# A change to a kernel

A Trainium2 kernel in raw Bass. Each change is traced through the code before it is run; then its result is given, and at the end why.

## The inputs

From the reference program:

~~~python
D_MODEL = 1024
BATCH = 1
SEQ = 512
DEPTH = 2
N_EVEN = (DEPTH + 1) // 2
N_ODD = DEPTH // 2
NORM_EPS = 1e-6
D_FF = 4 * D_MODEL
LRU_WIDTH = D_MODEL // 2
LRU_BLOCKS = 8
LRU_BLOCK = LRU_WIDTH // LRU_BLOCKS
CONV_WIDTH = 4
LRU_C = 8.0
RWKV_WIDTH = D_MODEL // 2
RWKV_HEAD = 64
RWKV_HEADS = RWKV_WIDTH // RWKV_HEAD
DECAY_LORA = 64
AAA_LORA = 64
GATE_LORA = 128
RWKV_LN_EPS = 64e-5
RWKV_COLS = 3 * RWKV_WIDTH + DECAY_LORA + AAA_LORA + GATE_LORA
AB_IN = 2 * LRU_WIDTH + RWKV_COLS
RET_HEADS = 4
RET_QK = D_MODEL
RET_V = 2 * D_MODEL
RET_DK = RET_QK // RET_HEADS
RET_DV = RET_V // RET_HEADS
RET_CHUNK = 128
RET_EPS = 1e-6
ROPE_BASE = 10000.0
RET_IN = 2 * RET_QK + 2 * RET_V
kernel_name = "hybrid_rglru_rwkv7_retention_trunk"
~~~

The reference program's inputs, by name, type and shape:

~~~text
x: float32 [1, 512, 1024]
norm_mix_pre: float32 [2, 1024]
norm_mix_post: float32 [2, 1024]
norm_ffn_pre: float32 [2, 1024]
norm_ffn_post: float32 [2, 1024]
ffn_w_in: float32 [2, 1024, 4096]
ffn_w_out: float32 [2, 4096, 1024]
ab_w_in: float32 [1, 1024, 2816]
ab_w_out: float32 [1, 1024, 1024]
lru_conv_w: float32 [1, 4, 512]
lru_conv_b: float32 [1, 512]
lru_wa: float32 [1, 8, 64, 64]
lru_ba: float32 [1, 512]
lru_wx: float32 [1, 8, 64, 64]
lru_bx: float32 [1, 512]
lru_lambda: float32 [1, 512]
rwkv_mu: float32 [1, 1792]
rwkv_w0: float32 [1, 512]
rwkv_w2: float32 [1, 64, 512]
rwkv_a0: float32 [1, 512]
rwkv_a2: float32 [1, 64, 512]
rwkv_g2: float32 [1, 128, 512]
rwkv_k_k: float32 [1, 512]
rwkv_k_a: float32 [1, 512]
rwkv_r_k: float32 [1, 512]
rwkv_ln_w: float32 [1, 512]
rwkv_ln_b: float32 [1, 512]
ret_w_in: float32 [1, 1024, 6144]
ret_w_out: float32 [1, 2048, 1024]
~~~

## The kernel

This version passes the check below. Parts that the changes do not touch are left out, as marked.

~~~python
from contextlib import ExitStack
import numpy as np
import concourse.bass as bass
from concourse import mybir
F32 = mybir.dt.float32
F32R = mybir.dt.float32r
ALU = mybir.AluOpType
ACT = mybir.ActivationFunctionType
P = 128
D = 1024
T = 512
KT = D // P
TT = T // P
FF = 4 * D
EPS = 1e-6
C = 64
NCH = T // C
PAIRS = 4
LRU_C = 8.0
LN_EPS = 64e-5
EXP_HALF = float(np.exp(-0.5))
RET_HEADS = 4
RET_DV = 512
CHUNK = 2048
RING = 3
QUARTERS = 4
def in_chunk(pair):
    return 4 * pair if pair else 1
def out_chunk(pair):
    return 7 + 4 * pair if pair + 1 < PAIRS else 16
AG_CHUNKS = [in_chunk(pair) + 2 for pair in range(PAIRS)]
FFN0_CHUNK = 17
RET_CHUNK0 = FFN0_CHUNK + 8 * QUARTERS
RET_AT = [RET_CHUNK0 + c for c in (0, 6, 14, 22)]
RET_LAST = RET_HEADS - 1
FFN1_CHUNK = RET_CHUNK0 + 8 * RET_HEADS
ALL_CHUNKS = FFN1_CHUNK + 8 * QUARTERS
V_NORM = 0
V_MU_LORA = 2 * 4 * KT
V_LAM = V_MU_LORA + 2
V_MIX = V_LAM + PAIRS
V_ONE = V_MIX + 3 * PAIRS
NVEC = V_ONE + 1
P_W2A2, P_G2, P_WA, P_WX, P_VEC = 0, 128, 256, 320, 384
(Q_W0, Q_A0, Q_KK, Q_KA, Q_RK, Q_CW, _, _, _, Q_CB, Q_BA, Q_BX, Q_LNW,
 Q_LNB) = range(P_VEC, P_VEC + 14)
NPAIR = P_VEC + 14
K_EYE, K_EYE2, K_HEAD1, K_HEADS = 0, 128, 192, 194
K_D16T, K_D16, K_O, K_LT, K_LE = (322 + 64 * i for i in range(5))
K_RESET = 322 + 64 * 5
NCONST = K_RESET + T
R_COS, R_SIN, R_DECAY = 0, T, 2 * T
NRET = 2 * T + RET_HEADS * T
SERIES = {
    "low_rank_products": "lin_w lin_a lin_g",
    "key_norms": "kk_sum kk_spread rk_sum",
# ... lines 57 to 63 stand in the diff
    "head_squares": "ys yc_sq ln_root",
    "copied_by_act": "m2_s z_by_token m4_s m4_ts e4_s v_by_token dt_s x2_s po_s yz_s yx_s k_by_token t1z_s b_by_token w1_s",
    "lru_factors": "lru_r lru_i lru_tanh lru_a lru_root gelu",
    "summed_by_dve": "nn nt o nt_n m2_ts arb m4_i e2_s azk m8_i ark po_ts ipt ip2 t1x_s w2_s g_s q_s",
    "unit_added_by_pool": "nt_i e1",
    "key_vectors": "cumlog cumlog_before k_factor kk_floor k_new kd_ready kk_inv rd_ready rk_ready pc_ready kk_ready "
                   "z_ready b_plain b_ready bonus",
    "lru_steps": "lru_iu lru_scale lru_drive lru_h ya_ready",
    "head_outputs": "yc ln_inv yn y_affine y_bonus yb_ready",
}
SERIES_OF = {name: (group, k, len(names.split())) for group, names in SERIES.items()
             for k, name in enumerate(names.split())}
def constants():
    c = np.zeros((P, NCONST), np.float32)
    row, col = np.arange(P)[:, None] % C, np.arange(C)[None, :]
    c[:, K_EYE:K_EYE + P] = np.eye(P)
    c[:, K_EYE2:K_EYE2 + C] = row == col
    head = np.arange(P) // C
    c[:, K_HEAD1:K_HEAD1 + 2] = head[:, None] == np.arange(2)[None, :]
    c[:, K_HEADS:K_HEADS + P] = head[:, None] == head[None, :]
    for at, r, k in ((K_D16T, col, row), (K_D16, row, col)):
        c[:, at:at + C] = (r > k) & (r // 16 == k // 16)
    c[:, K_O:K_O + C] = (row > col) & (row // 16 != col // 16)
    c[:, K_LT:K_LT + C] = row < col
    c[:, K_LE:K_LE + C] = row <= col
    c[:, K_RESET:] = np.arange(T)[None, :] % C != 0
    r = np.zeros((P, NRET), np.float32)
    inv = (1.0 / (np.float32(10000.0) ** (np.arange(P, dtype=np.float32) / P))).astype(np.float32)
    ang = (inv[:, None] * np.arange(T, dtype=np.float32)[None, :]).astype(np.float32).astype(np.float64)
    r[:, R_COS:R_COS + T] = np.cos(ang)
    r[:, R_SIN:R_SIN + T] = np.sin(ang)
    rel = np.arange(T)[None, :] - np.arange(P)[:, None]
    for h in range(RET_HEADS):
        decay = np.exp(np.log1p(-2.0 ** (-5.0 - h)) * np.maximum(rel, 0)) / 16.0
        r[:, R_DECAY + h * T:R_DECAY + (h + 1) * T] = np.where(rel >= 0, decay, 0.0)
    return c, r
class Count:
    def __init__(self):
        self.n = [0] * 8
    def next(self, b):
        self.n[b] += 1
        return self.n[b]
    def now(self, b):
        return self.n[b]
def trunk_kernel(nc, x, weights, pairs, vectors, const, ret_const, last_gain, out):
    with ExitStack() as ctx:
        def sb(name, cols, dt=F32):
            return ctx.enter_context(nc.sbuf_tensor(name, [P] + (cols if isinstance(cols, list) else [cols]), dt))
        sems = {}
        def S(name):
            name = SERIES_OF.get(name, (name,))[0]
            if name not in sems:
                sems[name] = ctx.enter_context(nc.semaphore(name))
            return sems[name]
        def nth(name, n):
            if name not in SERIES_OF:
                return S(name), n
            _, place, size = SERIES_OF[name]
            return S(name), (n - 1) * size + place + 1
        h = sb("h", [KT, T])
        f_at = (nc.sbuf_base + 31) // 32 * 32
        f = sb("f", [KT, T])
        fT = nc.alloc_sbuf_tensor_at("fT", [P, TT, D], F32, offset=f_at)
        XH = sb("XH", [KT, T], F32R)
        XL = sb("XL", [KT, T], F32R)
        ring = (nc.sbuf_base + 31) // 32 * 32
        sb("ring", RING * 2 * CHUNK + 8)
        raw, WL, WH = [], [], []
        for i in range(RING):
            at = ring + i * 8 * CHUNK
            raw.append(nc.alloc_sbuf_tensor_at(f"raw{i}", [P, CHUNK], F32, offset=at))
            WL.append(nc.alloc_sbuf_tensor_at(f"WL{i}", [P, CHUNK], F32R, offset=at))
            WH.append(nc.alloc_sbuf_tensor_at(f"WH{i}", [P, CHUNK], F32R, offset=at + 4 * CHUNK))
        cst = sb("cst", NCONST)
        vec = sb("vec", NVEC)
        rB = sb("rB", T)
        small = sb("small", [4, TT])
        pre_root, pre_rstd, post_root, post_rstd = (small[:, i, :] for i in range(4))
        epsc = sb("epsc", 3)
        sp = sb("sp", [12, PAIRS])
        squares = sb("squares", [3, TT])
        ARENA = 88512
        start = nc.sbuf_base + (ring - nc.sbuf_base) % 2048
        sb("arena", (start - nc.sbuf_base + ARENA) // 4 + 8)
        class Place:
            def __init__(self, at=start):
                self.at = at
            def __call__(self, name, cols, dt=F32):
                cols = cols if isinstance(cols, list) else [cols]
                t = nc.alloc_sbuf_tensor_at(name, [P] + cols, dt, offset=self.at)
                self.at += (int(np.prod(cols)) * 4 + 31) // 32 * 32
                assert self.at <= start + ARENA, (name, self.at - start)
                return t
        norm = Place()
        sq, sums, hn = norm("sq", [KT, T]), norm("sums", [2, T]), norm("hn", [2, T])
# ... lines 159 to 173 stand in the diff
        kkm, kkroot, kkinv, lnroot, lninv, PC = (ab(n, 8) for n in
                                                 ("kkm", "kkroot", "kkinv", "lnroot", "lninv", "PC"))
        ffn = Place(NORM)
        AH, AL = ffn("AH", [KT, T], F32R), ffn("AL", [KT, T], F32R)
        relu, squared = ffn("relu", [2, T]), ffn("squared", [2, T])
        hT, gain_row = ffn("hT", [TT, D]), ffn("gain_row", D)
        uT = nc.alloc_sbuf_tensor_at("uT", [P, TT, D], F32, offset=start)
        gates = Place()
        sg, rt = gates("sg", [4, T]), gates("rt", [4, T])
        re = Place(NORM)
        qkH, qkL, qk, BH, BL, yv = ([] for _ in range(6))
        for i in range(2):
            at = re.at
            over = Place(at)
            qH, kH = over(f"qH{i}", [2, T], F32R), over(f"kH{i}", [2, T], F32R)
            qL, kL = over(f"qL{i}", [2, T], F32R), over(f"kL{i}", [2, T], F32R)
            over = Place(at + 16 * T)
            q, k = over(f"q{i}", [2, T]), over(f"k{i}", [2, T])
            qkH.append((qH, kH))
            qkL.append((qL, kL))
            qk.append((q, k))
            BH.append(re(f"BH{i}", [4, T], F32R))
            yv.append(nc.alloc_sbuf_tensor_at(f"yv{i}", [P, 4, T], F32, offset=re.at))
            BL.append(re(f"BL{i}", [4, T], F32R))
        VH = re("VH", [TT, T], F32R)
        VL = nc.alloc_sbuf_tensor_at("VL", [P, TT, T], F32R, offset=start + 16 * T)
        SC_AT, NSC = [0, 512, 896, 1152], 1280
        SH = re("SH", NSC, F32R)
        Sc = nc.alloc_sbuf_tensor_at("Sc", [P, NSC], F32, offset=re.at)
        SL = re("SL", NSC, F32R)
        rc = re("rc", NRET)
        ysq = hn
        twin = [ctx.enter_context(nc.psum_tensor(f"bank{2 * i}", [P, 2 * T], F32)) for i in range(4)]
        bank = [twin[i // 2][:, i % 2 * T:(i % 2 + 1) * T] for i in range(8)]
        eye = cst[:, K_EYE:K_EYE + P]
        eye2 = cst[:, K_EYE2:K_EYE2 + C]
        heads = cst[:, K_HEADS:K_HEADS + P]
        head1 = cst[:, K_HEAD1:K_HEAD1 + 2]
        ones1 = vec[:, NVEC - 1:NVEC]
        X = [(XH[:, kt, :], XL[:, kt, :]) for kt in range(KT)]
        A = [(AH[:, kt, :], AL[:, kt, :]) for kt in range(KT)]
        B = [[(BH[i][:, k, :], BL[i][:, k, :]) for k in range(4)] for i in range(2)]
        def chunked(t):
            return t[:].rearrange("p (c t) -> p c t", t=C)
        def table(k):
            return cst[:, k:k + C][:, None, :].to_broadcast([P, NCH, C])
        def gain(layer, kind, kt):
            i = V_NORM + (layer * 4 + kind) * KT + kt
            return vec[:, i:i + 1]
        def pv(q, pair):
            return pp[pair % 2][:, q:q + 1]
        def size(c):
            return CHUNK // 2 if c in AG_CHUNKS else CHUNK
        def first_half_hi(act, c):
            act.wait_ge(S(f"half_loaded{c}"), 16)
            nc.scalar.activation(WH[c][:, :CHUNK // 2], raw[c][:, :CHUNK // 2], ACT.Copy).then_inc(S("half_hi"), 1)
        def second_half_hi(act, c):
            act.wait_ge(S(f"raw_loaded{c}"), 16)
            nc.scalar.activation(WH[c][:, CHUNK // 2:], raw[c][:, CHUNK // 2:], ACT.Copy).then_inc(S("w_hi"), 1)
        def first_half_lo(dve, c):
            dve.wait_ge(S("half_hi"), c + 1)
# ... lines 235 to 257 left out
        def units(pe, use, banks, ws, xs, left=0, tile_ready=None, part=None):
# ... lines 259 to 348 left out
        def pre_sums_dve(dve, m):
            for i in range(3):
# ... lines 351 to 353 left out
                nc.vector.tensor_tensor(sum_a, sum_a if i else sq[:, 0, :], sq[:, 2 * i + 2, :],
                                        ALU.add).then_inc(S("hsq_sum_a"), 1)
        def pre_sums_pool(pool, m):
            for i in range(3):
# ... lines 358 to 360 left out
                nc.gpsimd.tensor_tensor(sum_b, sum_b if i else sq[:, 1, :], sq[:, 2 * i + 3, :],
                                        ALU.add).then_inc(S("hsq_sum_b"), 1)
# ... lines 363 to 365 left out
        def post_sum_pool(pool, m):
            for i in range(3):
# ... lines 368 to 370 left out
                nc.gpsimd.tensor_tensor(sum_a, sum_a if i else sq[:, 0, :], sq[:, 2 * i + 2, :],
                                        ALU.add).then_inc(S("fsq_sum_a"), 1)
        def post_sum_dve(dve, m, i):
# ... lines 374 to 376 left out
            nc.vector.tensor_tensor(sum_b, sum_b if i else sq[:, 1, :], sq[:, 2 * i + 3, :],
                                    ALU.add).then_inc(S("fsq_sum_b"), 1)
        def add_to_h(ops, kt):
            ops.tensor_tensor(h[:, kt, :], h[:, kt, :], hn[:, kt % 2, :],
                              ALU.add).then_inc(S("h_odd" if kt % 2 else "h_even"), 1)
# ... lines 382 to 400 left out
        def add_to_f(dve, use, b, m, first):
# ... lines 402 to 405 left out
            else:
                nc.vector.tensor_tensor(f[:, m, :], f[:, m, :], bank[b][:], ALU.add).then_inc(S(f"acc_free{b}"), 1)
# ... lines 408 to 458 left out
        def out_by_token_dve(dve, use, c, q):
            def part(x, t, n):
                return x[:, t, n * T:(n + 1) * T]
            def stored(t):
                dve.wait_ge(S("token_rstd"), t + 1)
                for n in range(2):
                    dve.wait_ge(S("token_term"), n * TT + t + 1)
                    nc.vector.scalar_tensor_tensor(part(hT, t, n), part(uT, t, n), post_rstd[:, t:t + 1], part(hT, t, n),
                                                   ALU.mult, ALU.add).then_inc(S("out_ready"), 1)
            for n, banks in enumerate(TOKEN_BANKS):
                split_lo(dve, c + 6 + 2 * n)
                for t, b in enumerate(banks):
# ... lines 471 to 474 left out
                    else:
                        nc.vector.tensor_tensor(part(fT, t, n), part(fT, t, n), bank[b][:],
                                                ALU.add).then_inc(S(f"acc_free{b}"), 1)
                    if q == QUARTERS - 1:
# ... lines 479 to 482 left out
                        if n:
                            dve.wait_ge(S("token_squares"), TT + t + 1)
                            nc.vector.tensor_tensor(squares[:, 2, t:t + 1], squares[:, 0, t:t + 1], squares[:, 1, t:t + 1],
                                                    ALU.add).then_inc(S("token_sum"), 1)
# ... lines 487 to 590 left out
        def in_unit(pe, use, name, pair, part=(0, KT)):
# ... lines 592 to 598 left out
        def in_evac(dve, use, name, pair):
# ... lines 600 to 605 left out
            dst = {"r": Ur[:, 1:], "k": Uk[:, 1:], "v": Uv[:, 1:], "ax": Uax[:, 3:], "ag": Uag[:]}[name]
# ... lines 607 to 627 left out
        def two_turned(pe, pr, lhsT, rhs, signal):
            for i, par, j in CH:
                rows, cols = ROWS[j], square(par, i)
                mm = pe.matmul(two_sums(pr, j, par, i), lhsT[rows, cols], rhs[rows, :, cols], start=True, stop=True)
            mm.then_inc(S(signal), 1)
# ... lines 633 to 641 left out
        def turned(pe, pr, lhsT, rhs, signal):
            for i, par, j in CH:
                rows, cols = ROWS[j], square(par, i)
                mm = pe.matmul(bank[2 * pr + j][ROWS[par], i * C:(i + 1) * C], lhsT[rows, cols], rhs[rows, cols],
                               start=True, stop=True)
            mm.then_inc(S(signal), 1)
# ... lines 648 to 652 left out
        def of_twin(pr, w=0):
            return twin[pr][:].rearrange("p (b x) -> p b x", b=2)[:, :, w * T // 2:(w + 1) * T // 2]
        def halves(t):
            return t[:].rearrange("p (b x) -> p b x", b=2)
        def blocks_of_twin(pr, w=0):
            return twin[pr][:].rearrange("p (b x t) -> p b x t", b=2, t=C)[:, :, w * NCH // 2:(w + 1) * NCH // 2, :]
        def blocks(t):
            return t[:].rearrange("p (b i t) -> p b i t", b=2, t=C)
        def by_parity(t):
            return t[:].rearrange("p (i b t) -> p b i t", b=2, t=C)
# ... lines 663 to 683 left out
        def out_units(pe, use, pair, ms=range(KT)):
# ... lines 685 to 696 left out
        def front_pe(pe, use, p):
            def need(*names):
                for name in names:
                    pe.wait_ge(*nth(name, p + 1))
# ... lines 701 to 703 left out
            def low_ranks():
                w = pp[p % 2]
                pe.wait_ge(S(f"pp_loaded{p % 2}"), 16 * (p // 2) + 16)
                pe.matmul(bank[3][:], w[0:C, P_W2A2:P_W2A2 + P], lora[0:C, :], start=True, stop=True).then_inc(S("lin_w"), 1)
                pe.matmul(bank[4][:], w[C:P, P_W2A2:P_W2A2 + P], lora[C:P, :], start=True, stop=True).then_inc(S("lin_a"), 1)
            if p == PAIRS:
# ... lines 710 to 714 left out
                head_sums(pe, 6, ARK, "y_var")
# ... lines 716 to 729 left out
            else:
# ... lines 731 to 735 left out
                head_sums(pe, 6, ARK, "y_var")
# ... lines 737 to 753 left out
            pe.matmul(bank[2][:], pp[p % 2][:, P_G2:P_G2 + P], gate_in[:], start=True, stop=True).then_inc(S("lin_g"), 1)
            in_unit(pe, use, "v", p)
            need("lru_in", "decay_rate", "iclr")
            pe.wait_ge(S("gate_blocks"), 4 * p + 4)
            pe.matmul(bank[3][:], BDa[:], lax[:], start=True, stop=True).then_inc(S("gate_r"), 1)
            pe.matmul(bank[4][:], BDx[:], lax[:], start=True, stop=True).then_inc(S("gate_i"), 1)
            in_unit(pe, use, "ag", p)
            if p in FILLED:
                out_units(pe, use, p - 1, range(4))
        def chunks_pe(pe, use, p):
            def need(*names):
                for name in names:
                    pe.wait_ge(*nth(name, p + 1))
            def between(n):
                if p in FILLED:
                    y, m, k = (p - 1) % 2, 4 + n // 2, n % 2
                    units(pe, use, [out_bank(m, p - 1)], [[wtile(out_chunk(p - 1), i, m * P, D) for i in range(2)]],
                          [(yH[y][:, i, :], yL[y][:, i, :]) for i in range(2)], part=(k, k + 1))
            need("z_ready", "b_ready", "kk_spread", "bonus")
            vectors_to_t(pe, 3, W[5], W[6], "azb", 0 if p in FILLED else 1)
            need("lru_i", "rd_ready")
            two_vectors_to_t(pe, 2, W[6], z_r, "azb_t")
            pe.wait_ge(S("acc_free1"), use.now(1))
            vectors_to_n(pe, 1, W[6], W[5], "azb_n")
            between(0)
            need("nn", "nt", "g_out", "lru_r")
            turned(pe, 1, W[0], W[1], "m2")
            need("o")
            turned(pe, 3, W[1], W[0], "m2_t")
            need("nt_n")
            by_token(pe, 1, W[5], "z_turned")
            between(1)
            need("m2_s", "m2_ts")
            turned(pe, 1, W[10], W[9], "m4")
            need("e1")
            two_turned(pe, 3, W[9], unit_squared, "e2")
            need("arb")
            two_vectors_to_t(pe, 2, W[7], z_r, "azk_t")
            need("m4_s", "m4_ts", "m4_i")
            turned(pe, 1, W[0], W[11], "m8")
            need("e2_s")
            turned(pe, 3, W[1], W[10], "e4")
            need("z_by_token")
            by_token(pe, 1, W[2], "v_turned")
            between(2)
            need("m8_i", "e4_s")
            turned(pe, 1, W[9], W[5], "e8")
            need("azk", "v_by_token")
            kept(pe, 1, W[8], Vt, "x2")
            need("dt_s")
            turned(pe, 3, W[2], O, "po")
            turned(pe, 1, O, W[2], "po_t")
            need("x2_s", "ark")
            two_turned(pe, 2, W[2], z_x, "yz")
            by_token(pe, 1, W[7], "k_turned")
            between(3)
            need("po_s", "po_ts")
            kept(pe, 6, W[0], W[1], "po2")
            need("yz_s", "ipt")
            kept(pe, 7, W[4], W[10], "t1z")
            need("yx_s")
            kept(pe, 2, W[4], W[11], "t1x")
# ... lines 816 to 829 stand in the diff
                rows = ROWS[par]
                for j in range(2):
                    cols = square(j, i)
                    if c < NCH - 1:
                        to = bank[1 + par][ROWS[j], i * C:(i + 1) * C]
                        pe.matmul(to, Bt[rows, cols], W[9][rows, cols], start=True, stop=False)
                        mm = pe.matmul(to, Kt[rows, cols], Vt[rows, cols], start=False, stop=(c == 0))
                if c == 0:
                    mm.then_inc(S("state_full"), 1)
                for j in range(2):
                    cols = square(j, i)
                    to = bank[6 + par][ROWS[j], i * C:(i + 1) * C]
                    pe.matmul(to, W[9][rows, cols], lax[rows, cols], start=True, stop=False)
                    mm = pe.matmul(to, Vt[rows, cols], ARK[rows, cols], start=False, stop=(c == 0))
                mm.then_inc(S("over_tokens"), 1)
            over_tokens(0)
            need("g_s")
            over_tokens(1)
            need("q_s")
            for c in range(1, NCH):
                i, par = c // 2, c % 2
                prev = slice((c - 1) * C, c * C)
                pe.wait_ge(S("over_tokens"), NCH * p + c + 1)
                pe.wait_ge(S("state"), (NCH - 1) * p + c)
                if c < NCH - 1:
                    for rows in ROWS:
                        mm = pe.matmul(bank[1 + par][rows, i * C:(i + 1) * C], W[11][rows, square(par, i)], W[3][rows, prev],
                                       start=False, stop=True)
                    mm.then_inc(S("state_full"), 1)
                for rows in ROWS:
                    mm = pe.matmul(bank[6 + par][rows, i * C:(i + 1) * C], W[3][rows, prev], W[10][rows, square(par, i)],
                                   start=False, stop=True)
                if c == 6 and p in FILLED:
                    mm.then_inc(S("chunk_left"), 1)
                if c < NCH - 1:
                    pe.wait_ge(S("over_tokens"), NCH * p + c + 1)
                    over_tokens(c + 1)
                if c in (3, 5):
                    between(6 + c // 4)
            mm.then_inc(S("y_heads"), 1)
        def front_act(act, use, p):
            def need(*names):
                for name in names:
                    act.wait_ge(*nth(name, p + 1))
            def was(*names):
                for name in names:
                    act.wait_ge(*nth(name, p))
            def evac(name, dst, b, ready, func=ACT.Copy, **kw):
                need(name)
                nc.scalar.activation(dst[:], bank[b][:], func, **kw).then_inc(S(ready), 1)
            if p:
                was("y_heads")
                nc.scalar.activation(by_parity(Zt), blocks_of_twin(3), ACT.Copy).then_inc(S("ys"), 1)
            if p < PAIRS:
                act.wait_ge(S(f"pp_loaded{p % 2}"), 16 * (p // 2) + 16)
                evac("lin_w", W[3], 3, "decay_rate", ACT.Sigmoid, bias=pv(Q_W0, p))
                evac("lin_a", W[4], 4, "iclr", ACT.Sigmoid, bias=pv(Q_A0, p))
            if p:
                was("yc")
                nc.scalar.activation(ARK[:], Vt[:], ACT.Square).then_inc(S("yc_sq"), 1)
# ... lines 890 to 901 left out
                if p:
                    need("k_mixed")
                    nc.scalar.activation(W[7][:], W[1][:], ACT.Square, scale=pv(Q_KK, p)).then_inc(S("kk_sq"), 1)
                need("kk_floor")
                nc.scalar.activation(kkroot[:], kkm[:], ACT.Sqrt).then_inc(S("kk_root"), 1)
                if p:
                    split_hi(act, 4 * p + 2)
            if p:
                was("yb_ready")
                nc.scalar.activation(yH[(p - 1) % 2][:, 1, :], Zt[:], ACT.Copy).then_inc(S("yb_hi"), 1)
            if p < PAIRS:
                split_hi(act, 4 * p + 3)
                if p:
                    was("yb_ready")
                evac("lin_g", gout, 2, "g_out")
                evac("gate_r", ARB, 3, "lru_r", ACT.Sigmoid, bias=pv(Q_BA, p))
                evac("gate_i", Bt, 4, "lru_i", ACT.Sigmoid, bias=pv(Q_BX, p))
                need("lru_r")
                nc.scalar.activation(Kt[:], ARB[:], ACT.Tanh, scale=sp[:, 10, p:p + 1]).then_inc(S("lru_tanh"), 1)
                need("lru_tanh")
                nc.scalar.activation(ARB[:], ARB[:], ACT.Exp, scale=sp[:, 11, p:p + 1]).then_inc(S("lru_a"), 1)
                nc.scalar.activation(Kt[:], Kt[:], ACT.Sqrt).then_inc(S("lru_root"), 1)
                need("lru_scale")
                nc.scalar.activation(Uag[:], Uag[:], ACT.Gelu_apprx_tanh).then_inc(S("gelu"), 1)
                if p in FILLED:
                    ya_high(act, p)
                    split_hi(act, 4 * p + 4)
        FILLED = range(1, LAST)
        def ya_high(act, p):
            act.wait_ge(*nth("ya_ready", p + 1))
            nc.scalar.activation(yH[p % 2][:, 0, :], Bt[:], ACT.Copy).then_inc(S("ya_hi"), 1)
        def chunks_act(act, use, p):
            def need(*names):
                for name in names:
                    act.wait_ge(*nth(name, p + 1))
            def evac(name, dst, pr, ready):
                need(name)
                nc.scalar.activation(halves(dst), of_twin(pr), ACT.Copy).then_inc(S(ready), 1)
            def evac_bank(name, dst, b, ready):
                need(name)
                nc.scalar.activation(dst[:], bank[b], ACT.Copy).then_inc(S(ready), 1)
            def evac_tokens(name, dst, b, ready):
                need(name)
                nc.scalar.activation(blocks(dst), by_parity(bank[b]), ACT.Copy).then_inc(S(ready), 1)
            evac("m2", W[9], 1, "m2_s")
            evac_tokens("z_turned", Zt, 1, "z_by_token")
            evac("m4", W[11], 1, "m4_s")
            need("e2")
            nc.scalar.activation(halves(W[0]), of_twin(3, 1), ACT.Copy).then_inc(S("m4_ts"), 1)
            need("azk_t")
            evac("e4", W[5], 3, "e4_s")
            evac_tokens("v_turned", Vt, 1, "v_by_token")
            evac("e8", W[2], 1, "dt_s")
            evac_bank("x2", X2, 1, "x2_s")
            evac("po", W[0], 3, "po_s")
            if p not in FILLED:
                ya_high(act, p)
            evac("yz", W[10], 2, "yz_s")
            nc.scalar.activation(halves(W[11]), of_twin(2, 1), ACT.Copy).then_inc(S("yx_s"), 1)
            need("ya_lo")
# ... lines 962 to 968 stand in the diff
        MIXES = {"k": (Uk, W[1], 1), "r": (Ur, W[0], 0), "v": (Uv, W[2], 2)}
        def shift_mix(dve, p, name):
            U, dst, k = MIXES[name]
            mu = V_MIX + k * PAIRS + p
            nc.vector.tensor_tensor(mixdiff[:], U[:, 0:T], U[:, 1:T + 1], ALU.subtract).then_inc(S(name + "_diff"), 1)
            dve.wait_ge(S(name + "_diff"), p + 1)
            nc.vector.scalar_tensor_tensor(dst[:], mixdiff[:], vec[:, mu:mu + 1], U[:, 1:T + 1], ALU.mult,
                                           ALU.add).then_inc(S(name + "_mixed"), 1)
        def front_dve(dve, use, p):
            def need(*names):
                for name in names:
                    dve.wait_ge(*nth(name, p + 1))
            def was(*names):
                for name in names:
                    dve.wait_ge(*nth(name, p))
            def conv():
                nc.vector.tensor_scalar(lax[:], Uax[:, 0:T], pv(Q_CW, p), pv(Q_CB, p), ALU.mult, ALU.add).then_inc(S("conv"), 1)
                for k in range(1, 4):
                    dve.wait_ge(S("conv"), 3 * p + k)
                    nc.vector.scalar_tensor_tensor(lax[:], Uax[:, k:k + T], pv(Q_CW + k, p), lax[:], ALU.mult,
                                                   ALU.add).then_inc(S("lru_in" if k == 3 else "conv"), 1)
            def normalized():
                was("ln_spread", "yc")
                nc.vector.tensor_tensor(O[:], Vt[:], bank[7][:], ALU.mult).then_inc(S("yn"), 1)
                was("yn")
                nc.vector.tensor_scalar(O[:], O[:], pv(Q_LNW, p - 1), pv(Q_LNB, p - 1), ALU.mult,
                                        ALU.add).then_inc(S("y_affine"), 1)
                was("y_affine", "bonus")
                nc.vector.tensor_tensor(O[:], O[:], bonus[:], ALU.add).then_inc(S("y_bonus"), 1)
                was("y_bonus", "g_out")
                nc.vector.tensor_tensor(Zt[:], O[:], gout[:], ALU.mult).then_inc(S("yb_ready"), 1)
            def yb_low():
                was("yb_ready", "yb_hi")
                nc.vector.tensor_tensor(yL[(p - 1) % 2][:, 1, :], Zt[:], yH[(p - 1) % 2][:, 1, :],
                                        ALU.subtract).then_inc(S("yb_lo"), 1)
            def head_centred():
                was("ys", "y_sum")
                nc.vector.scalar_tensor_tensor(Vt[:], bank[5][:], -1.0 / C, Zt[:], ALU.mult,
                                               ALU.add).then_inc(S("yc"), 1)
            def head_inverse():
                was("ln_root")
                nc.vector.reciprocal(lninv[:], lnroot[:]).then_inc(S("ln_inv"), 1)
            def adds(*ms):
                for m in ms:
                    add_to_f(dve, use, out_bank(m, p - 1), m, p == 1)
            if p == PAIRS:
                last = [out_bank(m, LAST - 1) for m in range(KT)]
                for m in range(KT):
                    add_to_f(dve, use, last[m], m, False)
                    if m == 0:
                        head_centred()
                    if m == 2:
                        head_inverse()
                    if m == 3:
                        normalized()
                        yb_low()
                return
            if p:
                head_centred()
            else:
# ... lines 1029 to 1031 left out
            nc.vector.tensor_tensor_scan(W[5][:], cst[:, K_RESET:K_RESET + T], W[3][:], 0.0, ALU.mult,
                                         ALU.add).then_inc(S("cumlog"), 1)
# ... lines 1034 to 1036 left out
            nc.vector.tensor_scalar(X2[:], W[4][:], -1.0, pv(Q_KA, p), ALU.add, ALU.mult).then_inc(S("k_factor"), 1)
# ... lines 1038 to 1045 left out
            nc.vector.scalar_tensor_tensor(X2[:], X2[:], 1.0, W[1][:], ALU.add, ALU.mult).then_inc(S("k_new"), 1)
# ... lines 1047 to 1056 left out
            nc.vector.tensor_tensor(Rd[:], W[0][:], W[8][:], ALU.mult).then_inc(S("rd_ready"), 1)
# ... lines 1058 to 1088 left out
            nc.vector.tensor_tensor(Bt[:], Bt[:], lax[:], ALU.mult).then_inc(S("lru_iu"), 1)
            in_evac(dve, use, "ag", p)
            need("lru_a", "lru_root")
            nc.vector.scalar_tensor_tensor(Kt[:], ARB[:], 1.0, Kt[:], ALU.add, ALU.mult).then_inc(S("lru_scale"), 1)
# ... lines 1093 to 1098 left out
                ya_out(dve, p)
                adds(3)
                ya_low(dve, p)
        def lru_drive(dve, p):
            dve.wait_ge(*nth("lru_scale", p + 1))
            dve.wait_ge(*nth("lru_iu", p + 1))
            nc.vector.tensor_tensor(Kt[:], Kt[:], Bt[:], ALU.mult).then_inc(S("lru_drive"), 1)
        def lru_scan(dve, p):
            dve.wait_ge(*nth("lru_drive", p + 1))
            nc.vector.tensor_tensor_scan(Bt[:], ARB[:], Kt[:], 0.0, ALU.mult, ALU.add).then_inc(S("lru_h"), 1)
        def ya_out(dve, p):
            dve.wait_ge(*nth("lru_h", p + 1))
            dve.wait_ge(*nth("gelu", p + 1))
            nc.vector.tensor_tensor(Bt[:], Bt[:], Uag[:], ALU.mult).then_inc(S("ya_ready"), 1)
        def ya_low(dve, p):
            dve.wait_ge(*nth("ya_hi", p + 1))
            nc.vector.tensor_tensor(yL[p % 2][:, 0, :], Bt[:], yH[p % 2][:, 0, :], ALU.subtract).then_inc(S("ya_lo"), 1)
        def chunks_dve(dve, use, p):
            def need(*names):
                for name in names:
                    dve.wait_ge(*nth(name, p + 1))
            def masked(dst, pr, k, name, ready, w=0):
                need(name)
                nc.vector.tensor_tensor(blocks(dst), blocks_of_twin(pr, w), table4(k), ALU.mult).then_inc(S(ready), 1)
            def unit_added(dst, pr, name, ready):
                need(name)
                nc.vector.tensor_tensor(blocks(dst), blocks_of_twin(pr), table4(K_EYE2), ALU.add).then_inc(S(ready), 1)
            def copied(dst, pr, name, ready):
                need(name)
                nc.vector.tensor_copy(halves(dst), of_twin(pr)).then_inc(S(ready), 1)
            def add(m):
                if p in FILLED:
                    add_to_f(dve, use, out_bank(m, p - 1), m, p == 1)
            masked(W[1], 3, K_D16, "azb", "nn")
            masked(W[0], 2, K_D16T, "azb_t", "nt")
            masked(O, 3, K_O, "azb", "o")
            need("azb_n")
            nc.vector.tensor_tensor(chunked(W[4]), chunked(bank[1]), table(K_D16T), ALU.mult).then_inc(S("nt_n"), 1)
            copied(W[10], 3, "m2_t", "m2_ts")
            need("lru_iu")
            masked(lax, 2, K_LE, "azb_t", "arb", 1)
            need("m4_s")
            unit_added(W[1], 1, "m4", "m4_i")
            need("m4_ts", "nt_i", "e2")
            nc.vector.tensor_tensor(blocks(W[10]), blocks_of_twin(3), blocks(W[3]), ALU.add).then_inc(S("e2_s"), 1)
            masked(W[8], 2, K_LT, "azk_t", "azk")
            add(4)
            unit_added(W[9], 1, "m8", "m8_i")
            masked(ARK, 2, K_LE, "azk_t", "ark", 1)
            if p in FILLED:
                split_lo(dve, 4 * p + 4)
            else:
                lru_drive(dve, p)
                lru_scan(dve, p)
                ya_out(dve, p)
            copied(W[1], 1, "po_t", "po_ts")
            unit_added(W[4], 1, "po_t", "ipt")
            add(5)
            if p not in FILLED:
                ya_low(dve, p)
            need("po2")
# ... lines 1160 to 1169 stand in the diff
                nc.vector.tensor_scalar(W[3][:, c * C:(c + 1) * C], bank[1 + c % 2][:, c // 2 * C:(c // 2 + 1) * C],
                                        PC[:, c:c + 1], None, ALU.mult).then_inc(S("state"), 1)
                if c == 1:
                    add(6)
            add(7)
            if p not in FILLED:
                split_lo(dve, 4 * p + 4)
            if p:
                split_lo(dve, 4 * p + 5)
        def chunks_pool(pool, p):
            pool.wait_ge(*nth("nt", p + 1))
            nc.gpsimd.tensor_tensor(chunked(W[3]), chunked(W[0]), table(K_EYE2), ALU.add).then_inc(S("nt_i"), 1)
            pool.wait_ge(*nth("nt_n", p + 1))
            nc.gpsimd.tensor_tensor(chunked(W[4]), chunked(W[4]), table(K_EYE2), ALU.add).then_inc(S("e1"), 1)
        def front_pool(pool, p):
            if p and p + 1 < PAIRS:
                pool.wait_ge(*nth("y_affine", p))
                pool.dma_start(pp[(p + 1) % 2][:], pairs[p + 1]).then_inc(S(f"pp_loaded{(p + 1) % 2}"), 16)
        def mixers_ab(eng, use, front, chunks):
            for p in range(PAIRS):
                front(eng, use, p)
                chunks(eng, use, p)
            front(eng, use, PAIRS)
        def last_out_pe(pe, use):
            post_norm_pe(pe, 0)
        def last_out_act(act, use):
            for m in range(KT):
                square_f(act, 0, m, use, out_bank(m, LAST))
            split_hi(act, FFN0_CHUNK + 1)
            post_root_act(act, 0)
        def last_out_dve(dve, use):
            for m in range(KT):
                add_to_f(dve, use, out_bank(m, LAST), m, False)
                if m in (4, 6):
                    post_sum_dve(dve, 0, m // 2 - 2)
            split_lo(dve, FFN0_CHUNK + 1)
        def ab_uses(use):
            for j in range(2):
                use.next(j)
            for p in range(PAIRS):
                for name in UNITS:
                    use.next(in_bank(name, p))
                for m in range(KT if p else 0):
                    use.next(out_bank(m, p - 1))
        def ret_out_banks(hd):
            return [2, 3, 4, 5, 0, 1, 6, 7] if hd == RET_LAST else [2, 3, 4, 5] * 2
        def ret_pe(pe, use, m):
            for hd in range(RET_HEADS):
                n4 = 4 * hd
                c = RET_AT[hd]
                qH, kH = qkH[hd % 2]
                qL, kL = qkL[hd % 2]
                cols = [columns(c, 0), columns(c, 1), columns(c + 1, 0), columns(c + 1, 1)]
                if hd == 0:
                    chunk_ready(pe, c + 1)
                    ready = x_tiles(pe, m)
                    units(pe, use, [0, 1, 6, 7], cols, X, 1, ready, (0, 6))
                    pre_sums_pe(pe, m)
                    units(pe, use, [0, 1, 6, 7], cols, X, 0, ready, (6, 7))
                    pre_spread_pe(pe, m)
                    units(pe, use, [0, 1, 6, 7], cols, X, 0, ready, (7, 8))
# ... lines 1231 to 1380 left out
        def ret_dve(dve, use, m):
# ... lines 1382 to 1387 left out
            for hd in range(RET_HEADS):
# ... lines 1389 to 1398 left out
                for i, dst in enumerate(qk[here]):
# ... lines 1400 to 1413 left out
                    nc.vector.tensor_tensor(dst[:, 1, :], rt[:, 2, :], rt[:, 3, :], ALU.add).then_inc(S("qk_rotated"), 1)
# ... lines 1415 to 1507 left out
        def _(pool):
# ... lines 1509 to 1520 left out
            for m in range(3):
# ... lines 1522 to 1529 left out
                if m == 1:
                    for hd in range(RET_HEADS):
                        pool.wait_ge(S("ysq_ready"), 4 * hd + 2)
                        nc.gpsimd.tensor_tensor(sum_a, ysq[:, 0, :], ysq[:, 1, :], ALU.add).then_inc(S("ysq_summed"), 1)
                        pool.wait_ge(S("ysq_ready"), 4 * hd + 3)
                        pool.wait_ge(S("ysq_summed"), 2 * hd + 1)
                        nc.gpsimd.tensor_tensor(sum_a, sum_a, ysq[:, 0, :], ALU.add).then_inc(S("ysq_summed"), 1)
# ... lines 1537 to 1556 left out
        def _(act):
# ... lines 1558 to 1577 left out
            nc.scalar.activation(lora[0:C, :], lora[0:C, :], ACT.Tanh).then_inc(S("lora_ready"), 1)
            act.wait_ge(S("lora_mixed"), 2)
            nc.scalar.activation(gate_in[:], gate_in[:], ACT.Sigmoid).then_inc(S("lora_ready"), 1)
# ... lines 1581 to 1594 left out
        def _(dve):
# ... lines 1596 to 1607 left out
            def power_step(k):
                step(V.scalar_tensor_tensor(sp[:, 7, :], sp[:, 7, :], 1.0 / k, sp[:, 6, :], ALU.add, ALU.mult))
            dve.wait_ge(S("sp_exp"), 1)
            step(V.tensor_scalar(sp[:, 3, :], sp[:, 2, :], 2.0, None, ALU.add))
# ... lines 1612 to 1621 left out
            step(V.scalar_tensor_tensor(sp[:, 8, :], sp[:, 7, :], 1.0, sp[:, 5, :], ALU.add, ALU.mult))
            first_half_lo(dve, 0)
            dve.wait_ge(S("sp_max"), 1)
            step(V.scalar_tensor_tensor(sp[:, 9, :], sp[:, 8, :], 2.0, sp[:, 0, :], ALU.mult, ALU.add))
# ... lines 1626 to 1635 left out
            V.tensor_tensor(sum_a, sum_a, sum_b, ALU.add).then_inc(S("hsq_first"), 1)
# ... lines 1637 to 1641 left out
            for j, (U, dst) in enumerate(((Ur, lora), (Uk, gate_in))):
# ... lines 1643 to 1650 left out
                V.scalar_tensor_tensor(dst[:], mixdiff[:], vec[:, V_MU_LORA + j:V_MU_LORA + j + 1], U[:, 1:T + 1],
                                       ALU.mult, ALU.add).then_inc(S("lora_mixed"), 1)
# ... lines 1653 to 1671 left out
def weight_stream(a):
# ... lines 1673 to 1692 left out
    def mlp(layer):
        w1, w2 = a["ffn_w_in"][layer], a["ffn_w_out"][layer]
        for q in range(QUARTERS):
            for j in range(4):
                chunks.append(tile_rows(w1, every, s(q * D + j * 2 * P, 2 * P)))
            for j in range(4):
                if layer:
                    chunks.append(tile_rows(w2, s(q * D + j % 2 * T, T), s(j // 2 * T, T)))
                else:
                    chunks.append(tile_rows(w2, s(q * D, D), s(j * 2 * P, 2 * P)))
# ... lines 1703 to 1758 left out
~~~

## The check

Each version is built for the chip and then run in the instruction-level simulator with its race detector on. The run must end, and the outputs must be finite and agree with the reference within bounds. A version can fail by a data race, a semaphore race, a deadlock, NaN or inf, wrong values, a read of memory that it has not written, or a refusal by the build. The simulator fills memory that was never written with NaN and refuses most reads of bytes that still belong to an earlier tile. The race detector takes semaphore waits and drains, with what follows from them, as order. Queue order serves between TensorE's matmuls and transposes, except in the row-tile case below; on another engine it does not order a compute instruction's write after an earlier compute instruction's read, whatever the distance. It also counts as data races, when nothing orders them, two engines on one PSUM bank and 32-partition quadrant, reads included; two matmuls from different row tiles of one tiling mode into one bank and quadrant; and two Pool instructions in which different Q7 cores both read or both write the same 16 partitions, the cores being counted from each operand's start partition. A wait on an engine's compute instruction covers its earlier compute instructions. Most reads of SBUF or PSUM bytes last written under another tensor's name are refused, padding included.

## Change 1, to the kernel above

~~~diff
--- before.py
+++ after.py
@@ -57,7 +57,7 @@
     "head_norms": "y_sum y_var ln_spread",
     "gate_products": "gate_r gate_i",
     "chunk_products": "azb azb_t azb_n m2 m2_t z_turned m4 e2 azk_t m8 e4 v_turned e8 x2 po po_t yz k_turned po2 t1z t1x "
-                      "b_turned w1 w2 gg qq",
+                      "b_turned w gq",
     "low_rank_factors": "decay_rate iclr g_out",
     "decay_powers": "dec_inv dec dec_before",
     "key_roots": "kk_sq kk_root",
@@ -159,15 +159,18 @@
         sum_a, sum_b = sums[:, 0, :], sums[:, 1, :]
         NORM = norm.at
         ab = Place()
-        W = [ab(f"W{i}", T) if i not in (4, 5, 10) else None for i in range(12)]
+        W = [ab(f"W{i}", T) if i not in (0, 1, 4, 5, 10) else None for i in range(12)]
         unit_squared, z_r, z_x = ab("unit_squared", [2, T]), ab("z_r", [2, T]), ab("z_x", [2, T])
+        w_pair, b_a = ab("w_pair", [2, T]), ab("b_a", [2, T])
         W[4], W[10] = unit_squared[:, 0, :], unit_squared[:, 1, :]
+        W[0], W[1] = w_pair[:, 0, :], w_pair[:, 1, :]
+        Bt, lax = b_a[:, 0, :], b_a[:, 1, :]
         W[5], Rd = z_r[:, 0, :], z_r[:, 1, :]
         Zt, X2 = z_x[:, 0, :], z_x[:, 1, :]
         yH, yL = ([ab(f"{n}{i}", [2, T], F32R) for i in range(2)] for n in ("yH", "yL"))
-        Bt, Kt, Vt, ARB, ARK, O = (ab(n, T) for n in ("Bt", "Kt", "Vt", "ARB", "ARK", "O"))
+        Kt, Vt, ARB, ARK, O = (ab(n, T) for n in ("Kt", "Vt", "ARB", "ARK", "O"))
         bonus, gout, mixdiff = (ab(n, T) for n in ("bonus", "gout", "mixdiff"))
-        lora, gate_in, lax, Uag = (ab(n, T) for n in ("lora", "gate_in", "lax", "Uag"))
+        lora, gate_in, Uag = (ab(n, T) for n in ("lora", "gate_in", "Uag"))
         Ur, Uk, Uv, Uax = (ab(n, T + w) for n, w in (("Ur", 1), ("Uk", 1), ("Uv", 1), ("Uax", 3)))
         pp = [ab(f"pp{i}", NPAIR) for i in range(2)]
         BDa, BDx = ab("BDa", P), ab("BDx", P)
@@ -816,14 +819,11 @@
             need("k_by_token")
             by_token(pe, 1, W[6], "b_turned")
             between(4)
-            need("t1z_s", "ip2")
-            turned(pe, 2, W[8], W[0], "w1")
-            need("t1x_s")
-            turned(pe, 3, W[8], W[1], "w2")
+            need("t1z_s", "t1x_s", "ip2")
+            two_turned(pe, 2, W[8], w_pair, "w")
             between(5)
             need("w1_s", "b_by_token")
-            turned(pe, 1, W[7], Bt, "gg")
-            turned(pe, 2, W[7], lax, "qq")
+            two_turned(pe, 3, W[7], b_a, "gq")
             need("w2_s", "k_by_token")
             def over_tokens(c):
                 i, par = c // 2, c % 2
@@ -962,7 +962,7 @@
             evac_tokens("k_turned", Kt, 1, "k_by_token")
             evac_bank("t1z", W[0], 7, "t1z_s")
             evac_tokens("b_turned", Bt, 1, "b_by_token")
-            evac("w1", W[7], 2, "w1_s")
+            evac("w", W[7], 2, "w1_s")
             if p not in FILLED:
                 split_hi(act, 4 * p + 4)
             split_hi(act, 4 * p + 5)
@@ -1160,10 +1160,11 @@
             nc.vector.tensor_tensor(chunked(W[8]), chunked(bank[6]), table(K_EYE2), ALU.add).then_inc(S("ip2"), 1)
             need("t1x")
             nc.vector.tensor_copy(W[1][:], bank[2][:]).then_inc(S("t1x_s"), 1)
-            copied(W[9], 3, "w2", "w2_s")
-            unit_added(W[11], 1, "gg", "g_s")
-            need("qq", "rd_ready")
-            nc.vector.tensor_tensor(blocks(W[10]), by_parity(Rd), blocks_of_twin(2), ALU.add).then_inc(S("q_s"), 1)
+            need("w1_s")
+            nc.vector.tensor_copy(halves(W[9]), of_twin(2, 1)).then_inc(S("w2_s"), 1)
+            unit_added(W[11], 3, "gq", "g_s")
+            need("rd_ready")
+            nc.vector.tensor_tensor(blocks(W[10]), by_parity(Rd), blocks_of_twin(3, 1), ALU.add).then_inc(S("q_s"), 1)
             need("pc_ready")
             for c in range(NCH - 1):
                 dve.wait_ge(S("state_full"), (NCH - 1) * p + c + 1)
~~~

### Trace

1. The diff, hunk by hunk.
- SERIES: "chunk_products" loses "w1 w2 gg qq" and gains "w gq".
- Buffers: W[0] and W[1] become halves of w_pair; Bt and lax become halves of b_a; all are [2, T] or its halves.
- chunks_pe: "w" goes by two_turned into twin[2] (banks 4, 5). "gq" goes by two_turned into twin[3] (banks 6, 7). Before, "w2" used twin[3], "gg" twin[1] and "qq" twin[2].
- chunks_act: `evac("w", W[7], 2, "w1_s")`.
- chunks_dve: w2_s reads of_twin(2, 1) after w1_s; g_s reads twin[3] half 0; q_s reads twin[3] half 1.

2. Semaphore counts. nth gives (n - 1) * size + place + 1, and the size falls by two. PE signals b_turned, then w, then gq, one increment each, which is the order of the list's tail. The remaining waiters ask for "w" (ACT) and "gq" (DVE through unit_added). The lines for "w1", "w2", "gg" and "qq" are all removed from the three engines. "w1_s", "w2_s", "g_s" and "q_s" keep their places in their own groups, and DVE still makes them in the order t1x_s, w2_s, g_s, q_s, which ends the "summed_by_dve" list. This closes.

3. Buffers. w_pair and b_a take 2*T floats each, the same bytes as the four tensors they replace, so the arena total is unchanged. All accesses to W[0], W[1], Bt and lax now go through one tensor name per pair, so no bytes change names. `lax[:]` and `W[1][:]` on an access pattern are the form that W[4] and W[10] already use.

4. Is the new operand of "w" complete and its destination free? PE waits `need("t1z_s", "t1x_s", "ip2")`. t1z_s is ACT's write of W[0], t1x_s is DVE's write of W[1], and ip2 is DVE's write of W[8]. Twin[2] last held "yz" in both halves. `need("yz_s", "ipt")` and `need("yx_s")` stand earlier on PE, so both halves have been read. The two_sums body is left out. The e2 use writes both halves by the same helper, read as of_twin(3) and of_twin(3, 1), which matches the reads here.

5. Do ACT and DVE meet in twin[2]? ACT reads half 0 for w1_s; DVE reads half 1 for w2_s in the same banks. The line `need("w1_s")` before the DVE copy orders them, and w1_s implies that "w" is complete. Closed.

6. Are twin[3]'s earlier users gone before "gq" writes? Bank 6 held po2, read by ip2. Bank 7 held t1z, read by t1z_s. Both waits precede "w" on PE. The operands of "gq": W[7] by w1_s, Bt by b_by_token, lax by "arb", which PE waited for before azk_t. The write itself is in order.

7. Who touches banks 6 and 7 next? After the gq matmuls PE runs:
~~~
need("w2_s", "k_by_token")
over_tokens(0)
need("g_s")
over_tokens(1)
need("q_s")
~~~
For c = 0: i = 0, par = 0, rows = ROWS[0]. The state part writes `bank[1 + par]`, bank 1. The output part has `to = bank[6 + par][ROWS[j], i * C:(i + 1) * C]`, which is bank 6, columns 0 to 63, for j = 0 and 1, so all 128 partitions. `start=True` overwrites the first product there.

8. What orders that write after the reads of "gq"? `unit_added(W[11], 3, "gq", "g_s")` reads blocks_of_twin(3): columns 0 to 255 of banks 6 and 7, including the 64 columns in question. q_s reads columns 256 to 511 of both banks. PE's waits before over_tokens(0) are w2_s and k_by_token. Is w2_s late enough? On DVE the w2_s copy comes before g_s, and it depends only on w1_s. It can complete before gq's matmuls have even been issued. It therefore says nothing about g_s or q_s. The wait for g_s stands after over_tokens(0), and the wait for q_s after over_tokens(1).

9. Was it covered by the old banks? In the old layout twin[3] held only w2, and w2_s released it before over_tokens(0). gg lay in banks 2 and 3; bank 2 is first written by over_tokens(1), after need("g_s"). qq lay in banks 4 and 5, which over_tokens never writes. Moving both into twin[3] leaves the waits guarding the wrong banks.

10. The second trip, c = 1: par = 1, output to bank 7, columns 0 to 63, and state to bank 2. The g_s wait covers the first read, but DVE's q_s read of banks 6 and 7 is still unordered: need("q_s") comes only after over_tokens(1). So bank 7 has the same conflict with the q_s read, and bank 6 with both reads.

11. Could anything indirect order them? over_tokens(0)'s operands are Bt, W[9], Kt, Vt, lax and ARK. None depends on g_s or q_s, because W[11] and W[10] are first used at c = 1 in the later loop. between(5) stands before gq, so it adds nothing. The PSUM page of the Trainium skill says that a TensorE write and a VectorE read of one bank and quadrant at once collide, with no arbitration by the hardware. The check counts the unordered pair as a race.

12. Does a deadlock come first? PE needs w1_s for gq; ACT needs "w"; DVE needs w1_s and then "gq". No wait in this set depends on a later PE instruction, so progress continues to the conflict. It is reached at p = 0, on the first trip.

13. Weighing. The semaphore series, storage and operand legality close. The surviving fault is over_tokens(0) writing bank 6 with no wait on the g_s and q_s reads of twin[3], followed by over_tokens(1) writing bank 7 against the q_s read. The pair is unordered on every schedule. Wrong values in W[11] are a possible consequence, but the race should be reported first. The forecast is a data race on PSUM bank 6 between TensorE and VectorE.

Verdict before the run: it fails with a data race (chance of passing: 3 in 100).

### Result

The version failed with a data race.

~~~text
PsumBankConflict: PSUM bank conflict (core 0): DVE READ(bank6) and the earlier PE WRITE(bank6) both use PSUM bank 6, partitions 0-31, and nothing orders them: the earlier instruction is PE instruction #536 and engine DVE is only synchronized with PE instructions through #530.
Prior Instruction I-1141 :  PE Matmult out=[dt.float32@bank6_set:[[1024, 64], [1, 64]]] in=[dt.float32@ARK_81_set:[[512, 64], [1, 64]], dt.float32@Vt_79_set:[[512, 64], [1, 64]]] start_tensor_calc=False stop_tensor_calc=True tile_size=(64, 64) tile_position=(0, 0) 
Current Instruction I-10301 : DVE TensorTensor wait:S[chunk_products]>=24 out=[dt.float32@W11_68_set:[[512, 128], [1, 512]]] in=[dt.float32@bank6_set:[[1024, 128], [512, 2], [1, 256]], dt.float32@cst_set+128:[[1154, 128], [0, 2], [0, 4], [1, 64]]] op=AluOpType.add  update:S[summed_by_dve]++1
~~~

## Trying a fix

Steps 8 and 10 found this. DVE I-10301, waiting `chunk_products` >= 24, is g_s of p = 0 reading bank6; PE #536, I-1141, is over_tokens(0)'s ARK product there, beyond DVE's sync at #530. PE must await both g_s and q_s before over_tokens(0).

~~~diff
--- before.py
+++ after.py
@@ -843,8 +843,7 @@
                     mm = pe.matmul(to, Vt[rows, cols], ARK[rows, cols], start=False, stop=(c == 0))
                 mm.then_inc(S("over_tokens"), 1)
+            need("g_s", "q_s")
             over_tokens(0)
-            need("g_s")
             over_tokens(1)
-            need("q_s")
             for c in range(1, NCH):
                 i, par = c // 2, c % 2
~~~

Both DVE reads of twin[3] now finish before PE writes bank 6 or 7. They need only w1_s, gq and rd_ready, all available before over_tokens(0), so no cycle of waits arises; counts and storage stay unchanged. The two trips use different banks, so dropping the wait between them exposes no row-tile pair. The remaining risk is a fault in left-out helpers or in the next pair's bank use that this race hid. Chance of passing: 90 in 100.

The patched version passed the check.

The run confirms that both waits before `over_tokens(0)` clear the race, in the simulator and not on a chip. The patch cures it but gives up overlap: `over_tokens(0)` with g_s and q_s, `over_tokens(1)` with q_s; the bank 1 and 2 state products wait too. `over_tokens` never writes banks 4 and 5, so placing "gq" in twin[2] could be another mend, with `need("w2_s")` moved before it, since DVE reads "w" there; no run tried it.

## Why change 1 failed

The deciding rule, from the message, the check and the PSUM page of the Trainium skill, is that two engines using one bank and quadrant must be ordered, whichever columns they touch. w2_s is issued on DVE before the g_s add, so waiting for it orders neither read of "gq". Before the change, twin[3] held only w2, which w2_s released.

A chip could give wrong results: where the two accesses overlap, the PSUM page gives a collision error and mostly wrong read data, and a late g_s read would find columns 0 to 63 of bank 6 overwritten.

The trace in hindsight. Steps 7 and 8 decided it, and step 9 names what protected the original kernel.

Step 4 misquotes one read: DVE reads the first half of "e2" through `blocks_of_twin(3)`, not `of_twin(3)`, but the columns are the same. Step 2's count is confirmed by the wait value at p = 0.

Step 10's second conflict, bank 7 against the q_s read, is not named in the message; the patched version orders it too, and no run tested it alone. Step 4 rested on the left-out body of `two_sums`; the patched version's pass with the same helper agrees with its reading, in the simulator. Whether W[11] came out wrong was not observed.

To carry over. When matmul products are merged or moved to other PSUM banks, list the next TensorE write to each new bank and check that the wait before it covers the last read of the product now there, not of the product that used to be there.
